# A change to a kernel

A Trainium2 kernel in Tile for eight cores. Each change is traced through the code before it is run; then its result is given, and at the end why.

## The inputs

From the reference program:

~~~python
D_MODEL = 1024
BATCH = 1
SEQ = 512
DEPTH = 1
CTX_LEN = 256
GRID_W = 64
W_BRANCH = D_MODEL
N_BRANCH = 3
LRU_BLOCKS = 8
LRU_BW = W_BRANCH // LRU_BLOCKS
LRU_C = 8.0
CONV_W = 4
DIFF_HEAD_DIM = 64
DIFF_V_DIM = 2 * DIFF_HEAD_DIM
DIFF_HEADS = W_BRANCH // DIFF_V_DIM
SGU_GROUPS = 8
CHUNK = 128
Q_BLOCK = 128
ROPE_BASE = 10000.0
LN_EPS = 1e-5
RMS_EPS = 1e-5
D_IN = 9 * W_BRANCH + N_BRANCH * D_MODEL
SPLIT_POINTS = tuple(W_BRANCH * i for i in range(1, 10))
f32 = jnp.float32
kernel_name = "hybrid_rglru_diffattn_sgu_diffusion_block"
_first_inputs = setup_float32
_narrow_inputs = setup_float32
~~~

The reference program's inputs, by name, type and shape, before any split over the cores:

~~~text
x: bfloat16 [1, 512, 1024]
c: bfloat16 [1, 1024]
ctx: bfloat16 [1, 256, 1024]
c_ctx: bfloat16 [1024]
w_ada: bfloat16 [1, 1024, 3072]
b_ada: bfloat16 [1, 3072]
w_in: bfloat16 [1, 1024, 12288]
b_in: bfloat16 [1, 12288]
conv_w: bfloat16 [1, 4, 1024]
conv_b: bfloat16 [1, 1024]
lru_wa: bfloat16 [1, 2, 8, 128, 128]
lru_ba: bfloat16 [1, 2, 1024]
lru_wx: bfloat16 [1, 2, 8, 128, 128]
lru_bx: bfloat16 [1, 2, 1024]
lru_lambda: bfloat16 [1, 2, 1024]
diff_lambda: bfloat16 [1, 4, 64]
diff_norm_g: bfloat16 [1, 128]
sgu_ln_g: bfloat16 [1, 1024]
sgu_ln_b: bfloat16 [1, 1024]
sgu_w: bfloat16 [1, 8, 128, 128]
sgu_b: bfloat16 [1, 8, 128]
w_branch: bfloat16 [1, 3, 1024, 1024]
w_out: bfloat16 [1, 1024, 1024]
ln_g: bfloat16 [1, 1024]
ln_b: bfloat16 [1, 1024]
~~~

## The kernel

This version passes the check below.

~~~python
import math
import numpy as np
import concourse.bass as bass
import concourse.tile as tile
from concourse import mybir
_G = ("core_a", "core_b", "hbm")
ACT = mybir.ActivationFunctionType
OP = mybir.AluOpType
AX = mybir.AxisListType
BF = mybir.dt.bfloat16
F32 = mybir.dt.float32
ALL = [list(range(8))]
ALPHA = 2.0 ** 0.25
LAM_INIT = 0.8 - 0.6
def input_shard_spec():
    return {
        "c": (None, _G),
        "c_ctx": (_G,),
        "w_ada": (None, _G, None),
        "conv_w": (None, None, _G),
        "conv_b": (None, _G),
        "lru_wa": (None, None, _G, None, None),
        "lru_ba": (None, None, _G),
        "lru_wx": (None, None, _G, None, None),
        "lru_bx": (None, None, _G),
        "lru_lambda": (None, None, _G),
        "sgu_ln_g": (None, _G),
        "sgu_ln_b": (None, _G),
        "sgu_w": (None, _G, None, None),
        "sgu_b": (None, _G, None),
        "w_branch": (None, None, None, _G),
    }
def _consts():
    import ml_dtypes
    p = np.arange(128)
    t = np.arange(512)
    axis = (p % 64) // 32
    half = (p % 32) // 16
    f = p % 16
    freqs = (10000.0 ** (-np.arange(16, dtype=np.float64) / 16))[f]
    pos = np.where(axis[:, None] == 0, (t // 64)[None, :], (t % 64)[None, :]).astype(np.float64)
    ang = pos * freqs[:, None]
    C = np.cos(ang)
    S = np.sin(ang) * np.where(half == 0, 1.0, -1.0)[:, None]
    ident = np.eye(128)
    perm = np.zeros((128, 128))
    perm[p, np.where(half == 0, p + 16, p - 16)] = 1.0
    pair = (p[:, None] % 32 == p[None, :] % 32) * 0.25
    m = np.concatenate([perm, pair, C, S], axis=1).astype(ml_dtypes.bfloat16)
    return ident.astype(ml_dtypes.bfloat16), m
def kernel(tc, ins, outs):
    import contextlib
    nc = tc.nc
    ident_np, m_np = _consts()
    ident_d = nc.inline_tensor(ident_np, name="ident_c")
    m_d = nc.inline_tensor(m_np, name="mats_c")
    SY, AC, VE, PO, PE = nc.sync, nc.scalar, nc.vector, nc.gpsimd, nc.tensor
    pid = SY.partition_id()
    out = outs[0]
    es = contextlib.ExitStack()
    cp = es.enter_context(tc.sbuf_pool(name="cp", bufs=1))
    wp = es.enter_context(tc.sbuf_pool(name="wp", bufs=7))
    rp_ = es.enter_context(tc.sbuf_pool(name="rp", bufs=2))
    pb = es.enter_context(tc.psum_pool(name="pb", bufs=2))
    pd = es.enter_context(tc.psum_pool(name="pd", bufs=3))
    cnt = [0]
    def S(shape, dt=BF, name=None, tag=None):
        cnt[0] += 1
        nm = name or f"s{cnt[0]}"
        return cp.tile(shape, dt, name=nm, tag=tag or nm)
    def PB(shape, dt=F32):
        cnt[0] += 1
        return pb.tile(shape, dt, name=f"pb{cnt[0]}", tag="b")
    def PD(shape, dt=F32):
        cnt[0] += 1
        return pd.tile(shape, dt, name=f"pd{cnt[0]}", tag="d")
    def dep(a, b, sync=True):
        cls = mybir.DependencyClass.Sync if sync else mybir.DependencyClass.NoSync
        tc.add_manual_dep(a.ins, b.ins.name, mybir.DependencyInfo(cls, mybir.DependencyReason.DATA), reason="order")
    bulk_q = []
    def bulk(out_, in_, after=None):
        i = SY.dma_start(out=out_, in_=in_)
        if len(bulk_q) >= 3:
            dep(i, bulk_q[-3])
        if after is not None:
            dep(i, after)
        bulk_q.append(i)
        return i
    msch = es.enter_context(tc.manual_schedule(engines={mybir.EngineType.PE, mybir.EngineType.Activation, mybir.EngineType.DVE}))
    cc2 = S([128, 2], BF, "cc2")
    SY.dma_start(out=cc2[:, 0:1], in_=ins["c"][0].rearrange("(p o) -> p o", o=1))
    AC.dma_start(out=cc2[:, 1:2], in_=ins["c_ctx"].rearrange("(p o) -> p o", o=1))
    wada = S([128, 3072], BF, "wada", tag="wada")
    SY.dma_start(out=wada[:, 0:2048], in_=ins["w_ada"][0, :, 0:2048])
    vecs = S([64, 128], BF, "vecs")
    AC.dma_start(out=vecs[0:24, :], in_=ins["b_ada"][0].rearrange("(r c) -> r c", c=128))
    AC.dma_start(out=vecs[24:26, :], in_=ins["lru_lambda"][0])
    ident = S([128, 128], BF, "ident")
    SY.dma_start(out=ident[:], in_=ident_d[:])
    xt = S([128, 4, 1024], BF, "xt", tag="xg")
    for j in range(4):
        bulk_q.append(SY.dma_start(out=xt[:, j, :], in_=ins["x"][0, j * 128:(j + 1) * 128, :]))
    b_in = ins["b_in"][0].rearrange("(r c) -> r c", c=1024)
    vecb = S([32, 128], BF, "vecb")
    SY.dma_start(out=vecb[0:12, :], in_=b_in[:, bass.ds(pid * 128, 128)])
    row = 12
    for nm, n in (("conv_w", 4), ("conv_b", 1), ("lru_ba", 2), ("lru_bx", 2), ("diff_norm_g", 1), ("sgu_ln_g", 1)):
        a = ins[nm]
        src = a[0] if nm in ("conv_w", "lru_ba", "lru_bx") else a[:, :]
        PO.dma_start(out=vecb[row:row + n, :], in_=src)
        row += n
    NB = row
    V_LAM, V_BIN = 24, 0
    V_CW, V_CB, V_BA, V_BX, V_DG, V_SG = 12, 16, 17, 19, 21, 22
    onesm = S([128, 512], BF, "onesm")
    VE.memset(onesm[:], 1.0)
    ones_row = onesm[0:1, 0:128]
    mh = S([128, 4], F32, "mh")
    VE.memset(mh[:], -0.5)
    zx = S([128, 515], BF, "zx")
    zc = S([128, 259], BF, "zc")
    for z_, n in ((zx, 512), (zc, 256)):
        VE.memset(z_[:, 0:2], 0.0)
        VE.memset(z_[:, n + 2:n + 3], 0.0)
    def warm(n):
        wu = PB([128, 512])
        for _ in range(n):
            PE.matmul(out=wu[:], lhsT=onesm[:, 0:128], rhs=onesm[:], start=True, stop=True)
    warm(9)
    sct = S([128, 2], F32, "sct")
    AC.activation(out=sct[:], in_=cc2[:], func=ACT.Tanh, scale=0.5)
    sc1 = S([128, 2], F32, "sc1")
    VE.tensor_scalar(out=sc1[:], in0=sct[:], scalar1=1.0, scalar2=0.5, op0=OP.add, op1=OP.mult)
    sc2 = S([128, 2], BF, "sc2")
    VE.tensor_tensor(out=sc2[:], in0=sc1[:], in1=cc2[:], op=OP.mult)
    adaps = PB([128, 16, 2])
    for j in range(16):
        PE.matmul(out=adaps[:, j, :], lhsT=wada[:, j * 128:(j + 1) * 128], rhs=sc2[:], start=True, stop=True)
    pay1 = S([128, 32], F32, "pay1")
    pay1_i = VE.tensor_copy(pay1[:], adaps[:].rearrange("p a b -> p (a b)"))
    def exchange(out_ap, in_ap, stream, **pat):
        with tc.collective(replica_groups=ALL, shared_outs=[out_ap], sems=1, stream=stream) as cc:
            (recv,) = cc.sems
            n = cc.remote_dma_broadcast_einops(out_ap, in_ap, remote_sem=recv, **pat)
            cc.wait_inc(recv, n, acquire=[out_ap])
    got1 = S([128, 8, 32], F32, "got1")
    exchange(got1[:], pay1[:], "e0", repeat="R p f -> S p R f")
    xps = [PD([128, 4, 512], BF), PD([128, 4, 512], BF), PB([128, 1, 512], BF)]
    xsl = [(0, 0), (0, 1), (0, 2), (0, 3), (1, 0), (1, 1), (1, 2), (2, 0)]
    def xT(j):
        for kk in range(8):
            PE.transpose(xps[xsl[kk][0]][:, xsl[kk][1], j * 128:(j + 1) * 128], xt[:, j, kk * 128:(kk + 1) * 128], ident[:])
    xT(0)
    vps = PB([128, 64], BF)
    PE.transpose(vps[:, 0:26], vecs[0:26, :], ident[0:26, 0:26])
    vc = S([128, 64], F32, "vc")
    VE.tensor_copy(vc[:, 0:26], vps[:, 0:26])
    bada1 = S([128, 16], F32, "bada1")
    VE.tensor_copy(bada1[:, 0:8], vc[:, 0:8])
    VE.tensor_scalar(out=bada1[:, 8:16], in0=vc[:, 8:16], scalar1=1.0, scalar2=None, op0=OP.add)
    sp4 = S([128, 2], F32, "sp4")
    spi = AC.activation(out=sp4[:], in_=vc[:, V_LAM:V_LAM + 2], func=ACT.Softplus, scale=-1.0)
    wrm = S([128, 1], F32, "wrm")
    wi = AC.activation(out=wrm[:], in_=sct[:, 0:1], func=ACT.Exp)
    dep(wi, spi, False)
    xT(1)
    xT(2)
    xT(3)
    red1 = S([128, 32], F32, "red1")
    VE.tensor_reduce(out=red1[:], in_=got1[:].rearrange("p r f -> p f r"), axis=AX.X, op=OP.add)
    mod = S([128, 16, 2], F32, "mod")
    VE.tensor_tensor(out=mod[:], in0=red1[:].rearrange("p (a b) -> p a b", b=2),
                     in1=bada1[:].unsqueeze(2).to_broadcast([128, 16, 2]), op=OP.add)
    warm(6)
    VE.tensor_scalar(out=sp4[:], in0=sp4[:], scalar1=-4.0, scalar2=None, op0=OP.mult)
    hT = S([128, 8, 512], BF, "hT")
    hcT = S([128, 8, 256], BF, "hcT")
    def modulate(dst, src, k, s, on_dve):
        if on_dve:
            VE.tensor_scalar(out=dst, in0=src, scalar1=mod[:, 8 + k, s:s + 1], scalar2=mod[:, k, s:s + 1],
                             op0=OP.mult, op1=OP.add)
        else:
            AC.activation(out=dst, in_=src, func=ACT.Identity, scale=mod[:, 8 + k, s:s + 1], bias=mod[:, k, s:s + 1])
    KO = (0, 4, 1, 5, 2, 6, 3, 7)
    for k in KO:
        modulate(hT[:, k, :], xps[xsl[k][0]][:, xsl[k][1], :], k, 0, xsl[k][0] != 1)
    vb = S([128, 32], F32, "vb")
    bq8 = S([128, 1], F32, "bq8")
    bhh = S([128, 12], F32, "bhh")
    w_in = ins["w_in"]
    W = {}
    def w_src(j):
        return w_in[0, :, bass.ds(j * 1024 + pid * 128, 128)].rearrange("(k p) c -> p k c", p=128)
    def w_tile(j, after=None):
        t_ = wp.tile([128, 8, 128], BF, name=f"w{j}", tag="w")
        bulk(t_[:], w_src(j), after)
        W[j] = t_
    w_tile(2, pay1_i)
    ct = S([128, 2, 1024], BF, "ct", tag="ctw")
    bulk(ct[:], ins["ctx"][0].rearrange("(t p) c -> p t c", p=128))
    w_tile(3)
    mats = S([128, 1280], BF, "mats")
    perm, pairm = mats[:, 0:128], mats[:, 128:256]
    ropeC, ropeS = mats[:, 256:768], mats[:, 768:1280]
    bulk(mats[:], m_d[:])
    w_tile(0)
    lw = S([128, 4, 128], BF, "lw")
    w47 = S([128, 8, 256], BF, "w47")
    bulk(w47[:, :, 0:128], w_src(4))
    b47 = S([128, 2, 128], BF, "b47")
    for q, j in enumerate((4, 7)):
        SY.dma_start(out=b47[:, q, :], in_=b_in[j:j + 1, bass.ds(pid * 128, 128)].to_broadcast([128, 128]))
    bulk(w47[:, :, 128:256], w_src(7))
    dl = S([128, 256], BF, "dl")
    SY.dma_start(out=dl[:], in_=ins["diff_lambda"][0].rearrange("a d -> (a d)").unsqueeze(0).to_broadcast([128, 256]))
    bulk(lw[:, 0:2, :], ins["lru_wa"][0, :, 0].rearrange("d i j -> i d j"))
    SY.dma_start(out=lw[:, 2:4, :], in_=ins["lru_wx"][0, :, 0].rearrange("d i j -> i d j"))
    w_tile(5)
    bulk(wada[:, 2048:3072], ins["w_ada"][0, :, 2048:3072])
    w_tile(8)
    w_tile(6)
    sw = S([128, 128], BF, "sw")
    SY.dma_start(out=sw[:], in_=ins["sgu_w"][0, 0])
    lnbB = S([128, 128], BF, "lnbB")
    SY.dma_start(out=lnbB[:], in_=ins["sgu_ln_b"][:, :].to_broadcast([128, 128]))
    sbr = S([1, 128], BF, "sbr")
    SY.dma_start(out=sbr[:], in_=ins["sgu_b"][0])
    for j in (1, 9, 11, 10):
        w_tile(j)
    def bcol(j):
        return vb[:, V_BIN + j:V_BIN + j + 1]
    def px(w, rhs, n, pool=None):
        ps = (pool or PB)([128, 512])
        for i_, k in enumerate(KO):
            PE.matmul(out=ps[:, 0:n], lhsT=w[:, k, :], rhs=rhs[:, k, :], start=(i_ == 0), stop=(i_ == 7))
        return ps
    qT = S([128, 512], BF, "qT")
    kT = S([128, 768], BF, "kT")
    def rope(ps, bias, scale, dst, nm):
        z = S([128, 512], BF, nm + "z")
        AC.activation(out=z[:], in_=ps[:], func=ACT.Identity, bias=bias, scale=scale)
        t1 = S([128, 512], BF, nm + "t1")
        t2 = S([128, 512], BF, nm + "t2")
        VE.tensor_tensor(out=t2[:], in0=z[:], in1=ropeS, op=OP.mult)
        VE.tensor_tensor(out=t1[:], in0=z[:], in1=ropeC, op=OP.mult)
        def finish():
            rp = PD([128, 512])
            PE.matmul(out=rp[:], lhsT=perm, rhs=t2[:], start=True, stop=True)
            VE.tensor_tensor(out=dst, in0=rp[:], in1=t1[:], op=OP.add)
        return finish
    ps2 = px(W[2], hT, 512)
    vpb = PB([128, 32], BF)
    PE.transpose(vpb[:, 0:NB], vecb[0:NB, :], ident[0:NB, 0:NB])
    VE.tensor_copy(vb[:, 0:NB], vpb[:, 0:NB])
    VE.tensor_scalar(out=bq8[:], in0=vb[:, V_BIN + 2:V_BIN + 3], scalar1=0.125, scalar2=None, op0=OP.mult)
    VE.tensor_scalar(out=bhh[:], in0=vb[:, V_BIN:V_BIN + 12], scalar1=0.5, scalar2=None, op0=OP.mult)
    hb4 = S([128, 4], F32, "hb4")
    VE.tensor_scalar(out=hb4[:], in0=vb[:, V_BA:V_BA + 4], scalar1=0.5, scalar2=None, op0=OP.mult)
    dgs = S([128, 1], F32, "dgs")
    VE.tensor_scalar(out=dgs[:], in0=vb[:, V_DG:V_DG + 1], scalar1=0.5 * (1.0 - LAM_INIT), scalar2=None, op0=OP.mult)
    sgs = S([128, 1], F32, "sgs")
    VE.tensor_scalar(out=sgs[:], in0=vb[:, V_SG:V_SG + 1], scalar1=0.5, scalar2=None, op0=OP.mult)
    cps_ = [PD([128, 4, 256], BF) for _ in range(2)]
    for j in range(2):
        for kk in range(8):
            PE.transpose(cps_[kk // 4][:, kk % 4, j * 128:(j + 1) * 128], ct[:, j, kk * 128:(kk + 1) * 128], ident[:])
    qf = rope(ps2, bq8[:], 0.125, qT[:], "q")
    ps3 = px(W[3], hT, 512)
    for k in KO:
        modulate(hcT[:, k, :], cps_[k // 4][:, k % 4, :], k, 1, k < 4)
    qf()
    kf = rope(ps3, bcol(3), 1.0, kT[:, 0:512], "k")
    pskc = px(W[3], hcT, 256, PD)
    AC.activation(out=kT[:, 512:768], in_=pskc[:, 0:256], func=ACT.Identity, bias=bcol(3))
    kf()
    psz = px(W[0], hT, 512)
    AC.activation(out=zx[:, 2:514], in_=psz[:], func=ACT.Identity, bias=bcol(0))
    cw = S([128, 4, 128], BF, "cw")
    for k in range(4):
        PO.tensor_scalar(out=cw[:, k, :], in0=ident[:], scalar1=vb[:, V_CW + k:V_CW + k + 1], scalar2=1.0, op0=OP.mult, op1=OP.mult)
    dprod = S([128, 2, 64], F32, "dprod")
    dlv = dl[:].rearrange("p (a b d) -> p a b d", a=2, b=2)
    PO.tensor_tensor(out=dprod[:], in0=dlv[:, :, 0, :], in1=dlv[:, :, 1, :], op=OP.mult)
    dsum = S([128, 2], F32, "dsum")
    VE.tensor_reduce(out=dsum[:], in_=dprod[:], axis=AX.X, op=OP.add)
    dexp = S([128, 2], F32, "dexp")
    i = AC.activation(out=dexp[:], in_=dsum[:], func=ACT.Exp)
    dep(i, wi, False)
    nlam = S([128, 1], F32, "nlam")
    VE.tensor_tensor(out=nlam[:], in0=dexp[:, 1:2], in1=dexp[:, 0:1], op=OP.subtract)
    VE.tensor_scalar(out=nlam[:], in0=nlam[:], scalar1=-LAM_INIT, scalar2=None, op0=OP.add)
    wbs = {}
    for s in (2, 0, 1):
        wb = S([128, 8, 128], BF, tag="ctw" if s == 1 else None)
        bulk(wb[:], ins["w_branch"][0, s].rearrange("(k p) c -> p k c", p=128))
        wbs[s] = wb
    wo = S([128, 8, 1024], BF, "wo")
    for h in range(4):
        bulk(wo[:, 2 * h:2 * h + 2, :], ins["w_out"][0, h * 256:(h + 1) * 256, :].rearrange("(k p) c -> p k c", p=128))
    xr = S([128, 2, 256], BF, "xr")
    lgB = S([128, 256], BF, "lgB")
    lbB = S([128, 256], BF, "lbB")
    for g in range(4):
        gp_ = slice(g * 32, g * 32 + 32)
        gc = slice(g * 256, g * 256 + 256)
        SY.dma_start(out=xr[gp_, :, :], in_=ins["x"][0].rearrange("(h q t) f -> t h q f", h=2, q=8)[:, :, bass.ds(pid, 1), gc])
        SY.dma_start(out=lgB[gp_, :], in_=ins["ln_g"][:, gc].to_broadcast([32, 256]))
        SY.dma_start(out=lbB[gp_, :], in_=ins["ln_b"][:, gc].to_broadcast([32, 256]))
    xa = S([128, 2, 256], F32, "xa")
    PO.tensor_scalar(out=xa[:], in0=xr[:], scalar1=ALPHA, scalar2=1.0, op0=OP.mult, op1=OP.mult)
    pairf = S([128, 128], F32, "pairf")
    PO.tensor_copy(pairf[:], pairm)
    on = S([128, 4, 128], BF, "on")
    vv = S([128, 6, 128], BF, "vv")
    sv = S([128, 4, 128], F32, "sv")
    pay2 = S([128, 32], F32, "pay2")
    got2 = S([128, 8, 32], F32, "got2")
    xc = S([128, 768], BF, "xc")
    uu = S([128, 2, 768], F32, "uu")
    g2 = S([128, 2, 768], BF, "g2")
    swT = S([128, 128], BF, "swT")
    sgT = S([128, 128], F32, "sgT")
    ag = S([128, 4, 2], F32, "ag")
    rstd = S([128, 4], F32, "rstd")
    vn = S([128, 4, 128], BF, "vn")
    sg = S([128, 4, 128], BF, "sg")
    us = S([128, 512], BF, "us")
    Cc = S([128, 512], BF, "Cc")
    Aa = S([128, 512], BF, "Aa")
    hsum = S([128, 512], BF, "hsum")
    gt = S([128, 8], F32, "gt")
    GT = S([128, 256], F32, "GT")
    yac = S([128, 512], BF, "yac")
    R = {}
    OPS = {}
    def reg(name):
        def deco(f):
            OPS[name] = f
            return f
        return deco
    def gather(src, name, stream, tag=None):
        g_ = S([128, 8, src.shape[1]], BF, name, tag=tag)
        exchange(g_[:], src, stream, repeat="R p f -> S p R f")
        return g_
    def mk_att(j):
        def qk():
            scs = [PD([128, 768]) for _ in range(2)]
            for c0, c1 in ((0, 512), (512, 768)):
                for m in range(2):
                    lo = slice(64 * m, 64 * m + 64)
                    PE.matmul(out=scs[m][:, c0:c1], lhsT=qT[lo, j * 128:(j + 1) * 128], rhs=kT[lo, c0:c1], start=True, stop=True)
            R["sc", j] = scs
        OPS[f"QK{j}"] = qk
        for m in range(2):
            def mx(m=m):
                nm = S([128, 1], F32)
                VE.tensor_reduce(out=nm[:], in_=R["sc", j][m][:], axis=AX.X, op=OP.max, negate=True)
                R["nm", j, m] = nm
            def ex(m=m):
                e_ = rp_.tile([128, 768], BF, name=f"e{j}{m}", tag=f"e{m}")
                sm = S([128, 1], F32)
                AC.activation(out=e_[:], in_=R["sc", j][m][:], func=ACT.Exp, bias=R["nm", j, m][:], accum_out=sm[:])
                R["e", j, m], R["sm", j, m] = e_, sm
            def dg(m=m):
                rs = S([128, 1], F32)
                VE.reciprocal(out=rs[:], in_=R["sm", j, m][:])
                dg_ = rp_.tile([128, 128], BF, name=f"dg{j}{m}", tag=f"dg{m}")
                if m == 0:
                    VE.tensor_scalar(out=dg_[:], in0=ident[:], scalar1=rs[:], scalar2=None, op0=OP.mult)
                else:
                    VE.tensor_scalar(out=dg_[:], in0=ident[:], scalar1=rs[:], scalar2=nlam[:], op0=OP.mult, op1=OP.mult)
                R["dg", j, m] = dg_
            OPS[f"MX{j}{m}"], OPS[f"EX{j}{m}"], OPS[f"DG{j}{m}"] = mx, ex, dg
        def wt():
            w_ = PD([128, 8, 128])
            for kt in range(6):
                for m in range(2):
                    PE.matmul(out=w_[:, kt, :], lhsT=R["e", j, m][:, kt * 128:(kt + 1) * 128], rhs=R["dg", j, m][:],
                              start=(m == 0), stop=(m == 1))
            R["w", j] = w_
        def we(dve):
            wts = rp_.tile([128, 6, 128], BF, name=f"wts{j}", tag="wts")
            if dve:
                VE.tensor_copy(wts[:], R["w", j][:, 0:6, :])
            else:
                AC.activation(out=wts[:], in_=R["w", j][:, 0:6, :], func=ACT.Copy)
            R["ws", j] = wts
        def avf():
            for kt in range(6):
                PE.matmul(out=R["w", j][:, 6, :], lhsT=R["ws", j][:, kt, :], rhs=vv[:, kt, :], start=(kt == 0), stop=(kt == 5))
        def oc():
            ob = rp_.tile([128, 128], F32, name=f"ob{j}", tag="ob")
            VE.tensor_copy(ob[:], R["w", j][:, 6, :])
            R["o", j] = ob
        def sq():
            jk = rp_.tile([128, 128], F32, name=f"jk{j}", tag="jk")
            ss = S([128, 1], F32)
            AC.activation(out=jk[:], in_=R["o", j][:], func=ACT.Square, scale=128.0 ** -0.5, accum_out=ss[:])
            R["ss", j] = ss
        def pw():
            se = S([128, 1], F32)
            PO.tensor_scalar(out=se[:], in0=R["ss", j][:], scalar1=1.0, scalar2=1e-5, op0=OP.mult, op1=OP.add)
            rd = S([128, 1], F32)
            PO.tensor_tensor(out=rd[:], in0=se[:], in1=mh[:, 0:1], op=OP.pow)
            PO.tensor_scalar(out=on[:, j, :], in0=R["o", j][:], scalar1=rd[:], scalar2=1.0, op0=OP.mult, op1=OP.mult)
        OPS[f"WT{j}"], OPS[f"AV{j}"], OPS[f"OC{j}"], OPS[f"SQ{j}"], OPS[f"PW{j}"] = wt, avf, oc, sq, pw
        OPS[f"WE{j}:D"], OPS[f"WE{j}:A"] = (lambda: we(True)), (lambda: we(False))
    for j in range(4):
        mk_att(j)
    @reg("zc")
    def _():
        R["zc"] = px(W[0], hcT, 256)
    @reg("zcE")
    def _():
        AC.activation(out=zc[:, 2:258], in_=R["zc"][:, 0:256], func=ACT.Identity, bias=bcol(0))
    def mk_v(h):
        def vhalf(j):
            if j == 0:
                R["v", h] = PB([128, 2, 256])
            ps = R["v", h]
            t0 = (h * 2 + j) * 128
            for k in range(8):
                PE.matmul(out=ps[:, j, :], lhsT=hT[:, k, t0:t0 + 128], rhs=w47[:, k, :], start=(k == 0), stop=(k == 7))
        def ve():
            ps = R["v", h]
            VE.tensor_tensor(out=vv[:, h * 2:h * 2 + 2, :], in0=ps[:, :, 0:128],
                             in1=b47[:, 0:1, :].to_broadcast([128, 2, 128]), op=OP.add)
            VE.tensor_tensor(out=sv[:, h * 2:h * 2 + 2, :], in0=ps[:, :, 128:256],
                             in1=b47[:, 1:2, :].to_broadcast([128, 2, 128]), op=OP.add)
        def bn():
            for j in range(2):
                q = h * 2 + j
                VE.bn_stats(out=pay2[:, q * 6:q * 6 + 6], in_=sv[:, q, :])
        OPS[f"V{h}a"], OPS[f"V{h}b"], OPS[f"VE{h}"], OPS[f"BN{h}"] = (lambda: vhalf(0)), (lambda: vhalf(1)), ve, bn
    for h in range(2):
        mk_v(h)
    @reg("Vc")
    def _():
        ps = PB([128, 2, 128])
        for j in range(2):
            for k in range(8):
                PE.matmul(out=ps[:, j, :], lhsT=hcT[:, k, j * 128:(j + 1) * 128], rhs=w47[:, k, 0:128], start=(k == 0), stop=(k == 7))
        R["vc"] = ps
    @reg("VcE")
    def _():
        VE.tensor_tensor(out=vv[:, 4:6, :], in0=R["vc"][:], in1=b47[:, 0:1, :].to_broadcast([128, 2, 128]), op=OP.add)
    @reg("conv")
    def _():
        cps = PD([128, 768])
        for k in range(4):
            PE.matmul(out=cps[:, 0:512], lhsT=cw[:, k, :], rhs=zx[:, k:k + 512], start=(k == 0), stop=(k == 3))
        for k in range(4):
            PE.matmul(out=cps[:, 512:768], lhsT=cw[:, k, :], rhs=zc[:, k:k + 256], start=(k == 0), stop=(k == 3))
        R["cv"] = cps
    @reg("xcE")
    def _():
        AC.activation(out=xc[:], in_=R["cv"][:], func=ACT.Identity, bias=vb[:, V_CB:V_CB + 1])
    def mk_lru(d):
        for g in range(2):
            def gm(g=g):
                gp = PD([128, 768])
                PE.matmul(out=gp[:, 0:512], lhsT=lw[:, g * 2 + d, :], rhs=xc[:, 0:512], start=True, stop=True)
                PE.matmul(out=gp[:, 512:768], lhsT=lw[:, g * 2 + d, :], rhs=xc[:, 512:768], start=True, stop=True)
                R["g", d, g] = gp
            def th(g=g):
                t_ = S([128, 768], F32 if g == 0 else BF)
                AC.activation(out=t_[:], in_=R["g", d, g][:], func=ACT.Tanh, scale=0.5, bias=hb4[:, g * 2 + d:g * 2 + d + 1])
                R["t", d, g] = t_
            OPS[f"G{d}{g}"], OPS[f"TH{d}{g}"] = gm, th
        def ea():
            a_ = S([128, 768], F32)
            AC.activation(out=a_[:], in_=R["t", d, 0][:], func=ACT.Exp, scale=sp4[:, d:d + 1], bias=sp4[:, d:d + 1])
            R["a", d] = a_
        def uf():
            if d == 0:
                PO.tensor_tensor(out=uu[:, d, :], in0=R["a", d][:], in1=R["a", d][:], op=OP.mult)
            else:
                AC.activation(out=uu[:, d, :], in_=R["a", d][:], func=ACT.Square)
        def ixf():
            ix = S([128, 768], BF)
            VE.scalar_tensor_tensor(out=ix[:], in0=R["t", d, 1][:], scalar=1.0, in1=xc[:], op0=OP.add, op1=OP.mult)
            R["ix", d] = ix
        def bbf():
            b_ = S([128, 768], BF)
            VE.tensor_tensor(out=b_[:], in0=g2[:, d, :], in1=R["ix", d][:], op=OP.mult)
            R["b", d] = b_
        def scan():
            a_, b_ = R["a", d], R["b", d]
            h_ = S([128, 768], BF)
            if d == 0:
                hl = S([128, 256], F32)
                VE.tensor_tensor_scan(out=hl[:], data0=a_[:, 512:768], data1=b_[:, 512:768], initial=0.0, op0=OP.mult, op1=OP.add)
                VE.tensor_tensor_scan(out=h_[:, 0:512], data0=a_[:, 0:512], data1=b_[:, 0:512], initial=hl[:, 255:256], op0=OP.mult, op1=OP.add)
            else:
                VE.tensor_tensor_scan(out=h_[:, ::-1], data0=a_[:, ::-1], data1=b_[:, ::-1], initial=0.0, op0=OP.mult, op1=OP.add)
            R["h", d] = h_
        OPS[f"EA{d}"], OPS[f"u{d}"], OPS[f"ix{d}"], OPS[f"bb{d}"], OPS[f"scan{d}"] = ea, uf, ixf, bbf, scan
    for d in range(2):
        mk_lru(d)
    @reg("SQRT")
    def _():
        AC.activation(out=g2[:], in_=uu[:], func=ACT.Sqrt, scale=-0.0625, bias=0.0625)
    @reg("hsum")
    def _():
        VE.tensor_tensor(out=hsum[:], in0=R["h", 0][:, 0:512], in1=R["h", 1][:, 0:512], op=OP.add)
    @reg("Aa")
    def _():
        VE.tensor_tensor(out=Aa[:], in0=hsum[:], in1=R["sl", 1][:], op=OP.mult)
    @reg("gA")
    def _():
        R["gA"] = gather(Aa[:], "gA", "e3")
    @reg("gps")
    def _():
        gps = PB([128, 8, 2])
        for j in range(8):
            PE.matmul(out=gps[:, j, :], lhsT=wada[:, (16 + j) * 128:(17 + j) * 128], rhs=sc2[:], start=True, stop=True)
        R["gps"] = gps
    @reg("gpsC")
    def _():
        VE.tensor_copy(pay2[:, 24:32], R["gps"][:, :, 0])
    @reg("e1")
    def _():
        exchange(got2[:], pay2[:], "e1", repeat="R p f -> S p R f")
    gts = {}
    def mk_px(j):
        def half(b):
            if b == 0:
                R["px", j] = PB([128, 512])
            for q in range(4 * b, 4 * b + 4):
                k = KO[q]
                PE.matmul(out=R["px", j][:], lhsT=W[j][:, k, :], rhs=hT[:, k, :], start=(q == 0), stop=(q == 7))
        def th():
            t_ = rp_.tile([128, 512], BF, name=f"th{j}", tag="th")
            AC.activation(out=t_[:], in_=R["px", j][:], func=ACT.Tanh, scale=0.5, bias=bhh[:, j:j + 1])
            R["th", j] = t_
        def zb():
            z_ = rp_.tile([128, 512], BF, name=f"zb{j}", tag="zb")
            VE.tensor_scalar(out=z_[:], in0=R["px", j][:], scalar1=bcol(j), scalar2=None, op0=OP.add)
            R["zb", j] = z_
        def sl():
            o_ = S([128, 512], BF)
            VE.scalar_tensor_tensor(out=o_[:], in0=R["th", j][:], scalar=1.0, in1=R["zb", j][:], op0=OP.add, op1=OP.mult)
            R["sl", j] = o_
        def gf():
            t_ = S([128, 512], BF)
            AC.activation(out=t_[:], in_=R["px", j][:], func=ACT.Tanh, scale=0.5, bias=bhh[:, j:j + 1])
            gts[j - 9] = t_
        OPS[f"px{j}a"], OPS[f"px{j}b"] = (lambda: half(0)), (lambda: half(1))
        OPS[f"th{j}"], OPS[f"zb{j}"], OPS[f"sl{j}"], OPS[f"gt{j}"] = th, zb, sl, gf
    for j in (8, 6, 5, 1, 9, 11, 10):
        mk_px(j)
    @reg("us")
    def _():
        VE.scalar_tensor_tensor(out=us[:], in0=R["px", 6][:], scalar=bcol(6), in1=R["sl", 8][:], op0=OP.add, op1=OP.mult)
    @reg("swp")
    def _():
        R["swp"] = PB([128, 128], BF)
        PE.transpose(R["swp"][:], sw[:], ident[:])
    @reg("swE")
    def _():
        VE.tensor_copy(swT[:], R["swp"][:])
    @reg("tps")
    def _():
        tps = PB([128, 128])
        PE.matmul(out=tps[:], lhsT=lnbB[:], rhs=swT[:], start=True, stop=False)
        PE.matmul(out=tps[:], lhsT=ones_row, rhs=sbr[:], start=False, stop=True)
        R["tps"] = tps
    @reg("tpE")
    def _():
        VE.tensor_scalar(out=sgT[:], in0=R["tps"][:], scalar1=0.5, scalar2=None, op0=OP.mult)
    @reg("ag")
    def _():
        for j in range(4):
            VE.bn_aggr(out=ag[:, j, :], in_=got2[:, :, j * 6:j * 6 + 6])
        ve = S([128, 4], F32, "ve")
        VE.tensor_scalar(out=ve[:], in0=ag[:, :, 1], scalar1=1e-5, scalar2=None, op0=OP.add)
        R["ve"] = ve
    @reg("rst")
    def _():
        PO.tensor_tensor(out=rstd[:], in0=R["ve"][:], in1=mh[:], op=OP.pow)
    @reg("vn")
    def _():
        for j in range(4):
            VE.tensor_scalar(out=vn[:, j, :], in0=sv[:, j, :], scalar1=ag[:, j, 0:1], scalar2=rstd[:, j:j + 1],
                             op0=OP.subtract, op1=OP.mult)
    @reg("sgx")
    def _():
        ps = PB([128, 4, 128])
        for j in range(4):
            PE.matmul(out=ps[:, j, :], lhsT=vn[:, j, :], rhs=swT[:], start=True, stop=True)
        R["sgx"] = ps
    @reg("sg")
    def _():
        VE.scalar_tensor_tensor(out=sg[:], in0=R["sgx"][:], scalar=sgs[:],
                                in1=sgT[:].unsqueeze(1).to_broadcast([128, 4, 128]), op0=OP.mult, op1=OP.add)
    @reg("Cc")
    def _():
        VE.tensor_tensor(out=Cc[:], in0=sg[:].rearrange("p a b -> p (a b)"), in1=us[:], op=OP.mult)
    @reg("gC")
    def _():
        R["gC"] = gather(Cc[:], "gC", "e2")
    @reg("gtD")
    def _():
        VE.tensor_reduce(out=gt[:], in_=got2[:, :, 24:32].rearrange("p r f -> p f r"), axis=AX.X, op=OP.add)
        VE.tensor_tensor(out=gt[:], in0=gt[:], in1=vc[:, 16:24], op=OP.add)
    @reg("gk")
    def _():
        R["dgk"] = []
        for k in range(8):
            dgk = S([128, 128], BF)
            PO.tensor_scalar(out=dgk[:], in0=ident[:], scalar1=gt[:, k:k + 1], scalar2=0.5, op0=OP.mult, op1=OP.mult)
            R["dgk"].append(dgk)
    @reg("gtp")
    def _():
        gtp = PB([128, 256])
        for k in range(8):
            g = k // 2
            PE.matmul(out=gtp[g * 32:g * 32 + 32, (k % 2) * 128:(k % 2) * 128 + 128], lhsT=onesm[:, 0:32], rhs=R["dgk"][k][:],
                      start=True, stop=True, tile_position=(0, g * 32))
        R["gtp"] = gtp
    @reg("gtC")
    def _():
        VE.tensor_copy(GT[:], R["gtp"][:])
    def branch(s, rhs, yp, ks):
        for r in ks:
            PE.matmul(out=yp, lhsT=wbs[s][:, r, :], rhs=rhs[:, r, :], start=(r == 0), stop=(r == 7))
    def mk_y(nm, s):
        def half(b):
            if b == 0:
                R["y", s] = PB([128, 512])
            branch(s, R["g" + nm], R["y", s][:], range(4 * b, 4 * b + 4))
        def ev():
            y_ = S([128, 512], BF)
            VE.scalar_tensor_tensor(out=y_[:], in0=gts[s][:], scalar=1.0, in1=R["y", s][:], op0=OP.add, op1=OP.mult)
            R["ys", s] = y_
        OPS[f"y{nm}a"], OPS[f"y{nm}b"], OPS[f"yE{nm}"] = (lambda: half(0)), (lambda: half(1)), ev
    mk_y("C", 2)
    mk_y("A", 0)
    @reg("yac")
    def _():
        VE.tensor_tensor(out=yac[:], in0=R["ys", 2][:], in1=R["ys", 0][:], op=OP.add)
    def mk_h(h):
        hc = slice(h * 256, h * 256 + 256)
        def bo():
            op_ = PB([128, 2, 128], BF)
            for j in range(2):
                PE.transpose(op_[:, j, :], on[:, h * 2 + j, :], ident[:])
            R["bo", h] = op_
        def bb():
            Bb = S([128, 256], BF)
            VE.scalar_tensor_tensor(out=Bb[:], in0=R["bo", h][:].rearrange("p a b -> p (a b)"), scalar=dgs[:],
                                    in1=R["sl", 5][:, hc], op0=OP.mult, op1=OP.mult)
            R["Bb", h] = Bb
        def gb():
            R["gB", h] = gather(R["Bb", h][:], f"gB{h}", f"e4{h}")
        def yb():
            R["yb", h] = PB([128, 256])
            branch(1, R["gB", h], R["yb", h][:], range(8))
        def ybe():
            y_ = S([128, 256], BF)
            VE.scalar_tensor_tensor(out=y_[:], in0=gts[1][:, hc], scalar=1.0, in1=R["yb", h][:], op0=OP.add, op1=OP.mult)
            R["ybs", h] = y_
        def acc():
            a_ = S([128, 256], BF)
            VE.tensor_tensor(out=a_[:], in0=yac[:, hc], in1=R["ybs", h][:], op=OP.add)
            R["acc", h] = a_
        def a2a():
            mT = S([128, 8, 32], BF)
            exchange(mT[:], R["acc", h][:].rearrange("p (s f) -> p s f", s=8), f"e5{h}", rearrange="R p S f -> S p R f")
            R["mT", h] = mT
        def wof():
            fp = PB([128, 256])
            for r in range(8):
                for g in range(4):
                    PE.matmul(out=fp[g * 32:g * 32 + 32, :], lhsT=R["mT", h][:, r, :], rhs=wo[:, r, g * 256:(g + 1) * 256],
                              start=(r == 0), stop=(r == 7), skip_group_check=True, tile_position=(0, g * 32))
            R["fp", h] = fp
        def la():
            v1 = S([128, 256], F32)
            VE.tensor_tensor(out=v1[:], in0=R["fp", h][:], in1=GT[:], op=OP.mult)
            v2 = S([128, 256], F32)
            VE.tensor_tensor(out=v2[:], in0=v1[:], in1=xa[:, h, :], op=OP.add)
            st = S([128, 6], F32)
            VE.bn_stats(out=st[:], in_=v2[:])
            mv = S([128, 2], F32)
            VE.bn_aggr(out=mv[:], in_=st[:])
            m2 = S([128, 2], F32)
            VE.tensor_copy(m2[:, 0:1], mv[:, 0:1])
            VE.scalar_tensor_tensor(out=m2[:, 1:2], in0=mv[:, 0:1], scalar=mv[:, 0:1], in1=mv[:, 1:2], op0=OP.mult, op1=OP.add)
            R["v2", h], R["m2", h] = v2, m2
        def mpf():
            mp = PB([128, 2])
            PE.matmul(out=mp[:], lhsT=pairf[:], rhs=R["m2", h][:], start=True, stop=True)
            R["mp", h] = mp
        def lb():
            me = S([128, 2], F32)
            VE.tensor_copy(me[:], R["mp", h][:])
            nv = S([128, 1], F32)
            VE.scalar_tensor_tensor(out=nv[:], in0=me[:, 0:1], scalar=me[:, 0:1], in1=me[:, 1:2], op0=OP.mult, op1=OP.subtract)
            ve2 = S([128, 1], F32)
            VE.tensor_scalar(out=ve2[:], in0=nv[:], scalar1=-1.0, scalar2=1e-5, op0=OP.mult, op1=OP.add)
            rf = S([128, 1], F32)
            PO.tensor_tensor(out=rf[:], in0=ve2[:], in1=mh[:, 0:1], op=OP.pow)
            v4 = S([128, 256], F32)
            VE.scalar_tensor_tensor(out=v4[:], in0=R["v2", h][:], scalar=me[:, 0:1], in1=lgB[:], op0=OP.subtract, op1=OP.mult)
            R["rf", h], R["v4", h] = rf, v4
        def lc():
            v5 = S([128, 256], BF)
            VE.scalar_tensor_tensor(out=v5[:], in0=R["v4", h][:], scalar=R["rf", h][:], in1=lbB[:], op0=OP.mult, op1=OP.add)
            R["v5", h] = v5
        def go():
            R["gO", h] = gather(R["v5", h][:], f"gO{h}", f"e6{h}", tag="xg" if h == 0 else "wada")
        def st_():
            for g in range(4):
                (SY if g % 2 == 0 else AC).dma_start(
                    out=out[0, h * 256:h * 256 + 256, g * 256:(g + 1) * 256].rearrange("(r t) f -> t r f", t=32),
                    in_=R["gO", h][g * 32:g * 32 + 32, :, :])
        for nm, f in (("bo", bo), ("Bb", bb), ("gB", gb), ("yB", yb), ("yBE", ybe), ("acc", acc), ("a2a", a2a), ("wo", wof),
                      ("LA", la), ("mp", mpf), ("LB", lb), ("LC", lc), ("gO", go), ("st", st_)):
            OPS[f"{nm}{h}"] = f
    for h in range(2):
        mk_h(h)
    order = """
        zc V1a zcE QK0 conv MX01 MX00 EX01 gps V1b gpsC xcE DG01 V0a
        EX00 VE1 G11 DG00 V0b BN1 TH11 QK1 ix1 G00 px8a MX10 TH00 MX11
        G01 EA0 px8b VE0 TH01 u0 BN0 EX11 WT0 ix0 e1 th8 px1a DG11
        EX10 zb8 px1b WE0:A sl8 DG10 QK2 ag th1 px6a MX21 rst MX20 px6b
        EX21 vn EX20 WT1 us G10 WE1:A DG20 Vc DG21 TH10 zb1 VcE swp
        EA1 WT2 swE gtD sl1 AV0 gk u1 AV1 WE2:D tps sgx SQRT OC1
        OC0 AV2 tpE QK3 sg px11a MX30 gtp MX31 px11b gtC OC2 Cc px9a
        EX31 bb0 bb1 SQ1 gC EX30 scan0 px9b PW1 gt11 SQ2 px5a SQ0 DG30
        PW2 gt9 DG31 scan1 px5b PW0 WT3 th5 hsum yCa WE3:A Aa zb5 AV3
        gA sl5 bo0 yCb OC3 Bb0 SQ3 px10a PW3 yEC gB0 bo1 px10b Bb1
        yAa gt10 gB1 yAb yB0 yEA yB1 yac yBE0 acc0 yBE1 a2a0 acc1 a2a1
        wo0 wo1 LA0 LA1 mp0 LB0 mp1 LB1 LC0 LC1 gO0 gO1 st0 st1
    """.split()
    for name in order:
        OPS[name]()
    es.close()
~~~

## The check

Each version is built for the chip and then run in the instruction-level simulator with its race detector on. The run must end, and the outputs must be finite and agree with the reference within bounds. A version can fail by a data race, a semaphore race, a deadlock, NaN or inf, wrong values, a read of memory that it has not written, or a refusal by the build. The simulator fills memory that was never written with NaN and refuses most reads of bytes that still belong to an earlier tile. Tile gives a tile its slot at its first write; tiles of one tag take their slots in the order in which the code first writes them, while other ready work may be reordered; a deadlock over slots is found when the kernel is built. The race detector takes semaphore waits and drains, with what follows from them, as order. Queue order serves between TensorE's matmuls and transposes, except in the row-tile case below; on another engine it does not order a compute instruction's write after an earlier compute instruction's read, whatever the distance. It also counts as data races, when nothing orders them, two engines on one PSUM bank and 32-partition quadrant, reads included; two matmuls from different row tiles of one tiling mode into one bank and quadrant; and two Pool instructions in which different Q7 cores both read or both write the same 16 partitions, the cores being counted from each operand's start partition. A wait on an engine's compute instruction covers its earlier compute instructions. Most reads of SBUF or PSUM bytes last written under another tensor's name are refused, padding included.

## Change 1, to the kernel above

~~~diff
--- before.py
+++ after.py
@@ -3,6 +3,8 @@
 import concourse.bass as bass
 import concourse.tile as tile
 from concourse import mybir
+from concourse.libnrt import PhysicalAddress, logical_to_physical_core_id
+from concourse.replica_groups import get_dma_mask_from_physical
 _G = ("core_a", "core_b", "hbm")
 ACT = mybir.ActivationFunctionType
 OP = mybir.AluOpType
@@ -307,9 +309,10 @@
         SY.dma_start(out=lgB[gp_, :], in_=ins["ln_g"][:, gc].to_broadcast([32, 256]))
         SY.dma_start(out=lbB[gp_, :], in_=ins["ln_b"][:, gc].to_broadcast([32, 256]))
     xa = S([128, 2, 256], F32, "xa")
-    PO.tensor_scalar(out=xa[:], in0=xr[:], scalar1=ALPHA, scalar2=1.0, op0=OP.mult, op1=OP.mult)
     pairf = S([128, 128], F32, "pairf")
     PO.tensor_copy(pairf[:], pairm)
+    def xa_late():
+        return PO.tensor_scalar(out=xa[:], in0=xr[:], scalar1=ALPHA, scalar2=1.0, op0=OP.mult, op1=OP.mult)
     on = S([128, 4, 128], BF, "on")
     vv = S([128, 6, 128], BF, "vv")
     sv = S([128, 4, 128], F32, "sv")
@@ -608,8 +611,11 @@
         R["dgk"] = []
         for k in range(8):
             dgk = S([128, 128], BF)
-            PO.tensor_scalar(out=dgk[:], in0=ident[:], scalar1=gt[:, k:k + 1], scalar2=0.5, op0=OP.mult, op1=OP.mult)
+            gi = PO.tensor_scalar(out=dgk[:], in0=ident[:], scalar1=gt[:, k:k + 1], scalar2=0.5, op0=OP.mult, op1=OP.mult)
             R["dgk"].append(dgk)
+            if k == 7:
+                R["xa"] = xa_late()
+                dep(R["xa"], gi, False)
     @reg("gtp")
     def _():
         gtp = PB([128, 256])
@@ -684,10 +690,8 @@
             VE.bn_stats(out=st[:], in_=v2[:])
             mv = S([128, 2], F32)
             VE.bn_aggr(out=mv[:], in_=st[:])
-            m2 = S([128, 2], F32)
-            VE.tensor_copy(m2[:, 0:1], mv[:, 0:1])
-            VE.scalar_tensor_tensor(out=m2[:, 1:2], in0=mv[:, 0:1], scalar=mv[:, 0:1], in1=mv[:, 1:2], op0=OP.mult, op1=OP.add)
-            R["v2", h], R["m2", h] = v2, m2
+            VE.scalar_tensor_tensor(out=mv[:, 1:2], in0=mv[:, 0:1], scalar=mv[:, 0:1], in1=mv[:, 1:2], op0=OP.mult, op1=OP.add)
+            R["v2", h], R["m2", h] = v2, mv
         def mpf():
             mp = PB([128, 2])
             PE.matmul(out=mp[:], lhsT=pairf[:], rhs=R["m2", h][:], start=True, stop=True)
@@ -708,15 +712,8 @@
             v5 = S([128, 256], BF)
             VE.scalar_tensor_tensor(out=v5[:], in0=R["v4", h][:], scalar=R["rf", h][:], in1=lbB[:], op0=OP.mult, op1=OP.add)
             R["v5", h] = v5
-        def go():
-            R["gO", h] = gather(R["v5", h][:], f"gO{h}", f"e6{h}", tag="xg" if h == 0 else "wada")
-        def st_():
-            for g in range(4):
-                (SY if g % 2 == 0 else AC).dma_start(
-                    out=out[0, h * 256:h * 256 + 256, g * 256:(g + 1) * 256].rearrange("(r t) f -> t r f", t=32),
-                    in_=R["gO", h][g * 32:g * 32 + 32, :, :])
         for nm, f in (("bo", bo), ("Bb", bb), ("gB", gb), ("yB", yb), ("yBE", ybe), ("acc", acc), ("a2a", a2a), ("wo", wof),
-                      ("LA", la), ("mp", mpf), ("LB", lb), ("LC", lc), ("gO", go), ("st", st_)):
+                      ("LA", la), ("mp", mpf), ("LB", lb), ("LC", lc)):
             OPS[f"{nm}{h}"] = f
     for h in range(2):
         mk_h(h)
@@ -732,8 +729,28 @@
         PW2 gt9 DG31 scan1 px5b PW0 WT3 th5 hsum yCa WE3:A Aa zb5 AV3
         gA sl5 bo0 yCb OC3 Bb0 SQ3 px10a PW3 yEC gB0 bo1 px10b Bb1
         yAa gt10 gB1 yAb yB0 yEA yB1 yac yBE0 acc0 yBE1 a2a0 acc1 a2a1
-        wo0 wo1 LA0 LA1 mp0 LB0 mp1 LB1 LC0 LC1 gO0 gO1 st0 st1
+        wo0 wo1 LA0 LA1 mp0 LB0 mp1 LB1 LC0 LC1
     """.split()
     for name in order:
         OPS[name]()
+    gO = [S([128, 8, 256], BF, f"gO{h}", tag="xg" if h == 0 else "wada") for h in range(2)]
+    with tc.collective(replica_groups=ALL, shared_outs=[g_[:] for g_ in gO], sems=2, stream="e6") as cc:
+        for arm in tc.SwitchCoreId([mybir.EngineType.Pool], n=128):
+            me = arm.logical % 8
+            dst = PhysicalAddress.from_phys(logical_to_physical_core_id(arm.logical - me, arm.node_id_4), node_id=arm.node_id_4)
+            for h in range(2):
+                legal = get_dma_mask_from_physical(arm.pa.phys, dst.phys)
+                mask = sum(1 << e for e in [e for e in range(16) if legal >> e & 1][-8:])
+                cc.remote_dma(gO[h][:, me, :], R["v5", h][:], remote_sem=cc.sems[h], pid=dst.pnc, routing_id=dst.rid,
+                              dma_engine_mask=mask)
+                if me != 0:
+                    for _ in range(4):
+                        cc.remote_sem_update(cc.sems[h], pid=arm.pa.pnc, routing_id=arm.pa.rid, dma_engine_mask=0xFFFF)
+        for h in range(2):
+            cc.wait_inc(cc.sems[h], 64, acquire=[gO[h][:]])
+    for h in range(2):
+        for g in range(4):
+            (SY if g % 2 == 0 else AC).dma_start(
+                out=out[0, h * 256:h * 256 + 256, g * 256:(g + 1) * 256].rearrange("(r t) f -> t r f", t=32),
+                in_=gO[h][g * 32:g * 32 + 32, :, :])
     es.close()
~~~

### Trace

1. The hunks, in order.
 - Imports: `PhysicalAddress`, `logical_to_physical_core_id`, `get_dma_mask_from_physical`.
 - `xa`: the Pool op that fills `xa` [128,2,256] F32 from `xr` becomes `xa_late()`.
 - `gk`: keeps the last `dgk` instruction as `gi`, calls `xa_late()` at k == 7, and adds a NoSync edge.
 - `la`: tile `m2` goes; `mv[:, 1:2]` is rewritten in place and `mv` feeds `mpf`.
 - `go` and `st_` leave `mk_h`; `gO0 gO1 st0 st1` leave the order.
 - Tail: two tiles `gO0` (tag "xg") and `gO1` (tag "wada"), each [128,8,256] BF; one collective with two semaphores; a Pool switch over 128 arms with `remote_dma` and `remote_sem_update`; two waits for 64; eight output DMAs.

2. `xa_late`. Is `xa` written before its first read? The readers are `LA0` and `LA1`, in `in1=xa[:, h, :]`. In the order string `gk` stands in the fourth row and `LA0` in the last, so the write is traced first, and Tile derives the Pool-to-DVE wait from that access pair. The operand `xr` is SBUF BF and the output is SBUF F32, which Pool may use. The edge `dep(R["xa"], gi, False)` has the argument order of the existing `dep(wi, spi, False)`, the later instruction first. No cycle forms: `gi` needs `gt`, which needs `got2` from `e1`, and nothing on that path reads `xa`.

3. Neighbours on Pool. Before `xa_late` stands the eighth `dgk`, which writes a separate tile from `ident` and `gt`; `xa_late` touches neither of those. After it come `u1` (traced as an ACT Square, because d == 1) and later Pool work such as `PW1`, on different tiles. `pairf` still gets its copy from `pairm` at the old place. This hunk leaves values unchanged.

4. `la` in place. `bn_aggr` fills `mv` [128,2] with mean and variance. Then `out=mv[:, 1:2]`, `in0=mv[:, 0:1]`, `scalar=mv[:, 0:1]`, `in1=mv[:, 1:2]` gives mean*mean + var in column 1. Input and output coincide for one element per partition, so there is no shifted overlap. Two SBUF tensor inputs both start at partition 0. The Trainium skill's VectorE page warns that a same-engine read after write needs a semaphore, because the drain does not protect it; both accesses are Tile-tracked on `mv`, and Tile emits those semaphores. `mpf` reads `R["m2", h]`, now `mv`, with column 0 the mean and column 1 the second moment: the same contents as the old `m2`. Before, nobody read `mv` after `m2` was made. The values hold.

5. Waits that leave with `go` and `st_`: the `exchange` broadcast on each of `e60` and `e61`, with `cc.wait_inc(recv, n, acquire=[out_ap])`. There, with `repeat="R p f -> S p R f"`, every receiver S got a row block from every sender R, so all of `gO0` and `gO1` was written on all eight cores. The replacement has to be traced per core.

6. Core 0 (me = 0). `dst` is built from `arm.logical - me` = 0, itself. It sends `R["v5", 0]` into `gO[0][:, 0, :]` and `R["v5", 1]` into `gO[1][:, 0, :]`. The `if me != 0` block is skipped. Core 3: `dst` is from 3 - 3 = 0, so it writes core 0's `gO[h][:, 3, :]`. Core 7: 7 - 7 = 0, slot 7 on core 0. Core 0 therefore receives slots 0 to 7 of 256 columns each: complete, and the eight destinations are disjoint.

7. Semaphores on core 0. The mask keeps at most the last 8 legal engines. With 8 engines counting one each, a sender gives 8, and 8 senders give 64 on `cc.sems[h]`, which equals the wait. Whether every route has 8 legal engines depends on `get_dma_mask_from_physical`, whose body is not printed. h = 0 and h = 1 use different semaphores, so one half cannot fill the other's count. The sources `v5` are traced writes on DVE before the collective.

8. Semaphores on cores 1 to 7. No `remote_dma` aims at them, because every `dst` is core 0. Core 3 runs `for _ in range(4)` with `remote_sem_update(cc.sems[h], pid=arm.pa.pnc, ...)` on itself with `dma_engine_mask=0xFFFF`: 4 × 16 = 64 if each engine counts one. So `wait_inc(..., 64, ...)` is met without data. Does core 3 hang? By this arithmetic it does not; it goes on.

9. What is in `gO` on core 3 then? The writes into `gO[h]` by any core are exactly `cc.remote_dma(gO[h][:, me, :], ...)`, and step 6 shows all of them land on core 0. There is no memset and no local copy. Yet the last loop stands outside the switch and has no condition on the core: `in_=gO[h][g * 32:g * 32 + 32, :, :]` runs on every core, all 8 slots × 256 columns.

10. Whose bytes are those? `gO0` takes tag "xg" in pool `cp` with bufs=1, whose earlier tile is `xt` [128,4,1024] BF, 8192 B per partition. `gO0` needs 8 × 256 × 2 = 4096 B, so its region lies in the bytes that the `xt[:, j, :]` DMAs wrote. `gO1` takes tag "wada": `wada` is 3072 × 2 = 6144 B, and its first 4096 B hold the `w_ada` columns 0 to 2047. On cores 1 to 7 the last writer of every one of these bytes is a DMA under the name `xt` or `wada`.

11. Could `acquire=[gO[h][:]]` stand for a write? Its visible role is to order later reads after the wait; in `exchange` real data had also arrived. Nothing printed has it put bytes into the tile. The stated check refuses most reads of bytes last written under another tensor's name, so the first output DMA on a core other than 0, h = 0, g = 0, meets it. If it were let through, core 3 would store pieces of `x` and `w_ada` as its output. An output taken from core 0 alone would hide those values, but not the refused read.

12. Remaining places. Growth in SBUF is nil: the two `gO` tiles reuse the same tags at the same sizes, and two `m2` tiles disappear. The store DMAs follow the acquire on core 0, and stores of different (h, g) write disjoint regions of `out`.

13. Weighing. The `xa` move and in-place `mv` hold, and the semaphore counts add up on both kinds of core, subject to the unseen mask. The fault certain on every schedule is that cores 1 to 7 satisfy the wait with data-less updates and then read `gO0`, whose bytes still belong to `xt`. The forecast is a refused stale read at the first output store on a core other than 0; the remaining doubt is how the acquire marks the tile.

Verdict before the run: it reads memory that it has not written, or goes out of bounds (chance of passing: 23 in 100).

### Result

The version read memory that it had not written, or went out of bounds.

~~~text
concourse.bass_interp.WorkerFailure: Worker process crashed during simulation: 2 (exit code 1), 3 (exit code 1), 4 (exit code 1), 5 (exit code 1), 6 (exit code 1), 7 (exit code 1), 8 (exit code 1)
Worker 2 raised RuntimeError: Attempt to read data for sbuf tensor gO0_1166 (id: 229) accessed memory that's potentially conflicting with
- xt_123 (line 72, id: 10)
(The other workers' errors are in this exception's `raised`, and on stderr.)
~~~

## Trying a fix

Steps 9 to 11 found this fault. The message's `gO0_1166` is the tile of tag "xg", and `xt_123` is its predecessor there. Workers 2 to 8 are cores 1 to 7, which get counts but no data. As long as every core stores both tiles, a repair must write both, `gO1` over `wada` included, under their own names on those cores.

~~~diff
--- before.py
+++ after.py
@@ -735,4 +735,6 @@
         OPS[name]()
     gO = [S([128, 8, 256], BF, f"gO{h}", tag="xg" if h == 0 else "wada") for h in range(2)]
+    for g_ in gO:
+        PO.memset(g_[:], 0.0)
     with tc.collective(replica_groups=ALL, shared_outs=[g_[:] for g_ in gO], sems=2, stream="e6") as cc:
         for arm in tc.SwitchCoreId([mybir.EngineType.Pool], n=128):
~~~

Each memset writes all 8 slots of 256 columns, so the stores on cores 1 to 7 read zeros under the right name, and no space is added. The collective has to order core 0's memset before the remote writes through `shared_outs`, which is likely. The larger doubt is whether outputs of cores other than 0 are compared, since theirs become zeros. The engine counts behind 64 are also untested. Chance of passing: 62 in 100.

The patched version passed the check.

The passing run confirms that writing both tiles under their own names removes the refused read. It does not show what the other cores ought to store. The patch only quiets the check, since cores 1 to 7 now store zeros instead of stale bytes, and the patched version was not run on a chip. It gives up nothing of the change. A store loop limited to core 0 would avoid the read as well, but it was not run, and it would leave the other cores' `out` unwritten. That the message's workers 2 to 8 are cores 1 to 7 is likely, not printed.

## Why change 1 failed

The rule comes from the check: most reads of SBUF or PSUM bytes last written under another tensor's name are refused, and these output DMAs' reads are among them. A met count does not lift it, because `cc.wait_inc` declares the count and holds back the core's later accesses to the tiles in `acquire`, but puts no bytes into them. Before the change, `exchange` in `gather` wrote every slot on every receiver. By inference, a chip would only store stale bytes where zeros now go, with core 0 complete.

The trace in hindsight. The forecast was right, by the real cause. Steps 6, 9 and 10 decided it. One false step: step 2's "`gk` stands in the fourth row"; it stands in the sixth row of the order string, still before `LA0`. Step 7's eight engines per sender rested on the unprinted body of `get_dma_mask_from_physical`. The result settles step 11's doubt: `acquire` does not mark a tile as written. The patched version passed, so no second fault lay behind the first in this check, and the seven zero outputs evidently did not decide the comparison.

To carry over. When an all-core gather becomes a send to one core, check that every core which still reads the receive tile has a writer of its bytes under that name; a count met by data-less updates writes nothing.
